# A change to a kernel

A Trainium2 kernel in raw Bass. Each change is traced through the code before it is run; then its result is given, and at the end why.

## The inputs

From the reference program:

~~~python
D_MODEL = 1024
BATCH = 1
SEQ = 256
DEPTH = 1
MEM_LEN = 256
HEAD_DIM = 64
LRU_WIDTH = D_MODEL // 2
LRU_BLOCKS = 8
LRU_BLOCK_W = LRU_WIDTH // LRU_BLOCKS
CONV_W = 4
LRU_C = 8.0
MOBA_HEADS = 4
MOBA_WIDTH = MOBA_HEADS * HEAD_DIM
MOBA_BLOCK = 256
MOBA_TOPK = 3
Q_CHUNK = 128
MEM_HEADS = 4
MEM_WIDTH = MEM_HEADS * HEAD_DIM
MIX_WIDTH = LRU_WIDTH + MOBA_WIDTH + MEM_WIDTH
IN_WIDTH = 2 * LRU_WIDTH + 3 * MOBA_WIDTH + MEM_WIDTH
D_FF = ((8 * D_MODEL // 3 + 127) // 128) * 128
NORM_EPS = 1e-6
DEPTH_2 = 2
CHUNK = 64
Q_BLOCK = 128
EPS = 1e-6
MAX_OFFSET = 4096
HG_HEADS = 4
HG_DK = 128
HG_DV = 128
HG_WIDTH = HG_HEADS * HG_DV
MLA_HEADS = 8
MLA_NOPE = 64
MLA_ROPE = 32
MLA_V = 64
MLA_Q_LORA = 384
MLA_KV_LORA = 256
MLA_DQK = MLA_NOPE + MLA_ROPE
MLA_WIDTH = MLA_HEADS * MLA_V
ROPE_BASE = 10000.0
N_EXPERTS = 16
N_GROUPS = 4
EXPERTS_PER_GROUP = N_EXPERTS // N_GROUPS
TOPK_GROUPS = 1
TOP_K = 2
D_EXPERT = 512
IN_COLS = int(sum(IN_SIZES))
_drawn_inputs = setup_inputs
def setup_inputs(seed=0):
    out = dict(first_inputs(seed))
    for name, value in second_inputs(seed + 1).items():
        if name != "x":
            out[name + "_2"] = value
    return out
def setup_inputs(seed=0):
    import zlib
    import numpy as np
    out = dict(_drawn_inputs(seed))
    spreads = {}
    factors = {'ffn1_norm': 3.167,
     'mix_norm': 4.784,
     'mem_norm': 8.0,
     'lru_a_b': 27.211,
     'lru_x_b': 21.348,
     'moba_q_norm': 6.528,
     'moba_k_norm': 4.124,
     'mem_q_norm': 5.165,
     'mem_k_norm': 8.0,
     'ffn2_norm': 3.191,
     'norm1_g_2': 4.068,
     'hg_lb_logits_2': 4.631,
     'hg_norm_g_2': 29.069,
     'q_norm_g_2': 21.704,
     'kv_norm_g_2': 19.268,
     'final_g_2': 8.724,
     'lru_conv_b': 3.359,
     'norm2_g_2': 8.0,
     'router_bias_2': 8.0}
    for name, (base, spread) in spreads.items():
        noise = np.random.default_rng([zlib.crc32(name.encode()), seed]).standard_normal(out[name].shape)
        drawn = base * np.exp(spread * noise) if base else spread * noise
        out[name] = __import__('jax').numpy.asarray(drawn.astype(out[name].dtype))
    for name, factor in factors.items():
        out[name] = (out[name] * factor).astype(out[name].dtype)
    return out
~~~

## The kernel

This version passes the check below. Parts that the changes do not touch are left out, as marked.

~~~python
from contextlib import ExitStack
import numpy as np
import concourse.bass as bass
from concourse import mybir
F32 = mybir.dt.float32
F32R = mybir.dt.float32r
I32 = mybir.dt.int32
U8 = mybir.dt.uint8
ALU = mybir.AluOpType
ACT = mybir.ActivationFunctionType
AX = mybir.AxisListType
P = 128
SEQ = 256
T = SEQ // P
D = 1024
KC = D // P
# ... lines 17 to 22 left out
LAYERS = 2
HGH, DK = 4, 128
QL, KVL, ROPE, NOPE, MV = 384, 256, 32, 64, 64
MH = 8
DQK = NOPE + ROPE
NE, NG, EPG, DE = 16, 4, 4, 512
CHUNK = 64
FB = 256
RING = 6
TILE = 2048
LEVELS = [1, 2, 4, 8, 16, 32, 64, 128]
NEG = -1.0e30
MISC = QL + KVL + ROPE
ADA = 6 * D
ADA_SLABS = ADA // FB
def ffn_pos(n, kind, c):
    if kind == "down":
        return 3 * n - 1 if c == n - 1 else 3 * c + 4
    off = {"gate": 0, "up": 1}[kind]
    return off if c == 0 else 3 * c - 1 + off
def build(nc, a):
    ctx = ExitStack()
    with ctx:
        def sb(name, shape, dt=F32):
            return ctx.enter_context(nc.sbuf_tensor("sb_" + name, shape, dt))
        def sem(name):
# ... lines 49 to 58 stand in the diff
        ones = sb("ones", [P, P])
        pcol = sb("pcol", [P, 2, P])
        abcol = sb("abcol", [P, LAYERS, 48])
        modc = sb("modc", [P, LAYERS, 48])
        scol = sb("scol", [P, LAYERS, 2, KC])
        csilu = sb("csilu", [P, KC])
        stat = sb("stat", [P, 8, 32])
# ... lines 66 to 76 left out
        combT = sb("combT", [NE, SEQ])
# ... lines 78 to 81 left out
        arena_at = nc.sbuf_base
        arena = sb("arena", [P, 25600])
        def view(at, *shape):
            n = int(np.prod(shape))
            assert at + n <= 25600, (at, shape)
            v = arena[:, at:at + n]
            if len(shape) == 2:
                v = v.rearrange("p (a b) -> p a b", b=shape[1])
            if len(shape) == 3:
                v = v.rearrange("p (a b c) -> p a b c", b=shape[1], c=shape[2])
# ... lines 92 to 100 stand in the diff
        memx = view(19456, T, D)
        memT = view(21504, KC, SEQ)
        qk4 = view(6144, 4, 512)
        qkT = view(8192, 4, 2, SEQ)
# ... lines 105 to 124 left out
        prod = view(12800, T, HGH, P)
# ... lines 126 to 143 left out
        vh = xn[:, 1, :].rearrange("p (t c) -> p t c", t=T)
        cb = view(0, NE, SEQ)
# ... lines 146 to 154 stand in the diff
        put = rounded("put", 16896, 2, SEQ)
        ye_parts = rounded("ye_parts", 17408, 2, D)
        before = view(22400, P)
# ... lines 158 to 161 left out
        acc = bank[0:4]
        two = [b[:, :].rearrange("p (a c) -> p a c", a=2) for b in bank]
        rows, row_loads = {}, []
        def param(tile, name, ap, n):
            at = sum(v[2] for v in rows.values() if v[0] == tile)
# ... lines 167 to 191 left out
        def col(name, i=0, n=1):
            tile, at, _ = rows[name]
            return pcol[:, tile, at + i:at + i + n]
        stream, place, total = [], {}, 0
# ... lines 196 to 249 left out
        ring_full = [sem(f"ring_full{i}") for i in range(RING)]
        tiles_used = sem("tiles_used")
# ... lines 252 to 259 left out
        SLOT_COUNTS = dict(
            act=(("xg_act", NE), ("pos_out", NE // 2), ("ye_hi", NE)),
            pe=(("pos_turned", 1), ("gathered", 2 * NE), ("weights", NE // 2), ("pos_bc", NE // 2), ("scattered", NE)),
            v=(("pick", NE // 2), ("posT", 1), ("xg_dve", NE), ("w_next", NE // 2), ("w_slot", NE // 2),
# ... lines 264 to 269 stand in the diff
        @block.sync
        def _(sp):
            sp.dma_start(x[:, :, :], a["x"][0].rearrange("(t p) d -> p t d", p=P)).then_inc(s["x_in"], 16)
            def load(pos, src, i=0):
                if not (isinstance(i, int) and pos < RING):
                    sp.wait_ge(tiles_used, RING * i + (pos - RING + 1))
                n, k = src.shape[2], src.shape[1]
                dst = ring[:, pos % RING, 0:n * k].rearrange("p (k n) -> p k n", k=k)
                sp.dma_start(dst, src).then_inc(ring_full[pos % RING], 16)
            for entry in stream:
# ... lines 280 to 283 left out
                _, n, gate, up, down = entry
                def step(i, c, first=False):
                    load(pos + ffn_pos(n, "gate", c), gate(i, c), i)
                    load(pos + ffn_pos(n, "up", c), up(i, c), i)
                    if not first:
                        load(pos + 3 * (c - 1) + 4, down(i, c - 1), i)
                j0, turns = loop_shape(n)
# ... lines 291 to 301 left out
        def _(pool):
# ... lines 303 to 317 left out
            pool.affine_select(out=ident[:, :], in_=ident[:, :], compare_op=ALU.not_equal, fill=1.0,
                               base=0, pattern=[[-1, P]], channel_multiplier=1).then_inc(s["ident"], 1)
# ... lines 320 to 328 left out
            for t in range(T):
                ins = pool.affine_select(out=dist[:, t, :], in_=dist[:, t, :], compare_op=ALU.is_ge, fill=-NEG,
                                         base=t * P, pattern=[[-1, SEQ]], channel_multiplier=1)
# ... lines 332 to 347 left out
            pool.wait_ge(s["csilu"], 1)
            for l in range(LAYERS):
# ... lines 350 to 381 stand in the diff
                pool.iota(slot_col[:, 0:1], [[0, 1]], base=0, channel_multiplier=1, allow_small_or_imprecise_dtypes=True)
                link(pool.memset(before, 1.0))
                pool.affine_select(out=before, in_=before, compare_op=ALU.is_ge, fill=0.0, base=-1,
                                   pattern=[[1, P]], channel_multiplier=-1).then_inc(s["slot_patterns"], 1)
                pool.wait_ge(s["xn_hi"], l + 1)
                pool.tensor_tensor(xn_parts[:, 1], xn[:, :, :], xn_parts[:, 0].bitcast(F32), ALU.subtract)\
                    .then_inc(s["xn_lo"], 1)
            pool.dma_start(fin[:, :], a["final_g_2"].partition_broadcast(P)).then_inc(s["final_in"], 16)
        @block.scalar
        def _(act):
            A = act.activation
            def used(name):
                act.wait_ge(tiles_used, place[name] + 1)
            def root(run):
                act.wait_ge(s["ms"], run)
                A(stat[:, 2, :], stat[:, 1, :], ACT.Sqrt).then_inc(s["root"], 1)
            def turn(run, dst, scale, bias):
                act.wait_ge(s["xnT"], run)
                for k in range(KC // 2):
                    src = bank[4 + k // 2][:, (k % 2) * SEQ:(k % 2 + 1) * SEQ]
                    ins = A(dst[:, k, :], src, ACT.Identity, scale=scale(k), bias=bias(k) if bias else 0.0)
                ins.then_inc(s["hT_act"], 1)
            def swiglu(name, n, base):
                pos = place[name]
                def step(i, c, late=True):
                    j = 2 * i + c
                    p = c % 2
                    act.wait_ge(tiles_used, RING * i + (pos + (0 if c == 0 else 3 * c - 1) + 1))
                    if late:
                        act.wait_ge(s["hidden"], j + (base - 1))
                    A(small_a[:, p, :], bank[4 + 2 * p][:, :], ACT.Silu).then_inc(s["silu"], 1)
                j0, turns = loop_shape(n)
                for c in range(j0):
                    step(0, c, base + c >= 2)
# ... lines 416 to 421 stand in the diff
                def step(i, c):
                    p = c % 2
                    act.wait_ge(tiles_used, 2 * RING * i + (pos0 + expert_pos("up", c) + 1))
                    if c >= 2:
                        act.wait_ge(s["hidden"], 4 * i + (base + c - 1))
                    A(small_a[:, p, 0:2 * P], bank[4 + p][:, 0:2 * P], ACT.Silu).then_inc(s["silu"], 1)
                def gathered(i, g):
                    for r in (0, 2):
                        act.wait_ge(s["gathered"], 4 * i + (32 * l + 4 * g + r + 1))
                        for k in (2 * r, 2 * r + 1):
                            ins = A(hT[:, k, :], bank[6][:, (k % 2) * SEQ:(k % 2 + 1) * SEQ], ACT.Identity,
                                    scale=scol[:, l, 1, k:k + 1], bias=modc[:, l, 24 + k:25 + k])
                        ins.then_inc(s["xg_act"], 1)
                def ye(i, e):
                    act.wait_ge(tiles_used, 2 * RING * i + (pos0 + expert_pos("down", 2 * e + 1) + 1))
# ... lines 437 to 439 left out
                    for half in range(2):
                        ins = A(ye_parts[:, 0, half * 512:(half + 1) * 512], bank[6 + half][:, :], ACT.Copy,
                                scale=w_slot[:, e % 2:e % 2 + 1])
# ... lines 443 to 472 left out
            def gain(name, off=0):
                return lambda k: col(name, off + k)
# ... lines 475 to 477 left out
            act.wait_ge(s["pcol"], 1)
            A(csilu[:, :], col("c", 0, KC), ACT.Silu).then_inc(s["csilu"], 1)
            act.wait_ge(s["small_in"], 1)
# ... lines 481 to 493 stand in the diff
            root(next(roots))
            turn(3, hT, gain("mix"), None)
# ... lines 496 to 505 left out
            A(v2[:, 0], two[0], ACT.Copy).then_inc(s["moba_v"], 1)
# ... lines 507 to 519 left out
            A(lt[:, :, :], lt[:, :, :], ACT.Sqrt, scale=2.0).then_inc(s["lru_mult"], 1)
# ... lines 521 to 535 left out
            act.wait_ge(s["att_pv"], 1)
            A(mixT[:, 4:6, :], two[4], ACT.Copy)
# ... lines 538 to 545 stand in the diff
                turn(5 + 2 * l, hT, lambda k: scol[:, l, 0, k:k + 1], lambda k: modc[:, l, k:k + 1])
                for n in range(2):
# ... lines 548 to 578 left out
                for n, L in enumerate(LEVELS):
# ... lines 580 to 589 left out
                    sb_ = scan_b[:, :].rearrange("p (m two c) -> p m two c", two=2, c=L)
# ... lines 591 to 597 left out
                for t in range(T):
                    act.wait_ge(s["mla_max"], T * l + t + 1)
                    for r in range(8 * t, 8 * t + 8):
                        ins = A(mlp_p[:, r, :], mlp_p[:, r, :], ACT.Exp, bias=stat[:, 4, r:r + 1],
                                scale=DQK ** -0.5, accum_out=stat[:, 5, r:r + 1])
# ... lines 603 to 618 left out
                A(rt[:, 0, :], bank[0][:, 0:T * NE], ACT.Sigmoid).then_inc(s["scores"], 1)
                A(xn_parts[:, 0], xn[:, :, :], ACT.Copy).then_inc(s["xn_hi"], 1)
                act.wait_ge(s["overflow"], run)
# ... lines 622 to 628 stand in the diff
                    swiglu(f"moe.{l}", 2 * NE, base)
                    if l < LAYERS - 1:
# ... lines 631 to 636 left out
        def _(pe):
            mm, tr = pe.matmul, pe.transpose
            def landed(pos, i=0):
                pe.wait_ge(ring_full[pos % RING], 16 * i + 16 * (pos // RING + 1))
            def turn(run):
                pe.wait_ge(s["xn"], run)
                for k in range(KC):
                    for t in range(T):
                        ins = tr(bank[4 + k // 2][:, (k % 2) * SEQ + t * P:(k % 2) * SEQ + (t + 1) * P],
# ... lines 646 to 652 stand in the diff
                landed(pos)
                w = slot_view(pos, FB)
# ... lines 655 to 658 left out
                ins.then_inc(tiles_used, 1)
            def by_token(name, out, lhs=None, n=FB):
# ... lines 661 to 668 left out
                ins.then_inc(tiles_used, 1)
# ... lines 670 to 679 left out
            def swiglu(name, n, base):
                pos = place[name]
                def first(i, c, late=True):
                    j, p = 2 * i + c, c % 2
                    if late:
                        pe.wait_ge(s["hidden"], j + (base - 1))
                    for b in range(2):
                        at = pos + (0 if c == 0 else 3 * c - 1) + b
                        landed(at, i)
                        w = slot_view(at, FB)
                        for jj in range(2):
                            for k in range(KC):
                                ins = mm(bank[4 + 2 * p + b][:, jj * SEQ:(jj + 1) * SEQ], w[:, k, jj * P:(jj + 1) * P],
                                         hT[:, k, :], start=k == 0, stop=k == KC - 1)
                        ins.then_inc(tiles_used, 1)
                def second(i, c, at, start=False, stop=False):
                    pe.wait_ge(s["hidden"], 2 * i + (c + base + 1))
                    h = small_b[:, c % 2, :].rearrange("p (k s) -> p k s", k=2)
                    rows_product(pos + at, h, acc, start, stop, i)
                j0, turns = loop_shape(n)
                first(0, 0, base >= 2)
                for c in range(1, j0):
                    first(0, c, base + c >= 2)
                    second(0, c - 1, 3 * (c - 1) + 4, start=c == 1)
                with pe.Fori(0, turns) as i:
                    for c in (j0, j0 + 1):
# ... lines 706 to 711 stand in the diff
                comb = rt[:, 15, :].rearrange("p (t e) -> p t e", t=T)
                def first(i, c):
                    p = c % 2
                    if c % 4 == 0:
                        pe.wait_ge(s["xg_act"], 2 * i + (16 * l + c // 2 + 2))
                        pe.wait_ge(s["xg_dve"], 2 * i + (16 * l + c // 2 + 2))
                    if c >= 2:
                        pe.wait_ge(s["hidden"], 4 * i + (base + c - 1))
                    xg = hT[:, :, (c % 4 // 2) * P:(c % 4 // 2 + 1) * P]
                    for b, kind in enumerate(("gate", "up")):
                        at = pos0 + expert_pos(kind, c)
                        landed(at, 2 * i)
                        w = slot_view(at, FB)
                        for jj in range(2):
                            for k in range(KC):
                                ins = mm(bank[4 + p][:, (2 * b + jj) * P:(2 * b + jj + 1) * P], w[:, k, jj * P:(jj + 1) * P],
                                         xg[:, k, :], start=k == 0, stop=k == KC - 1)
                        ins.then_inc(tiles_used, 1)
                def second(i, c):
                    if c % 2 == 0 and c:
                        pe.wait_ge(s["ye_hi"], 2 * i + (16 * l + c // 2))
                        pe.wait_ge(s["ye_lo"], 2 * i + (16 * l + c // 2))
                    pe.wait_ge(s["hidden"], 4 * i + (base + c + 1))
                    at = pos0 + expert_pos("down", c)
                    landed(at, 2 * i)
                    w = slot_view(at, 1024)
                    for kk in range(2):
                        for half in range(2):
                            ins = mm(bank[6 + half][:, :], small_b[:, c % 2, kk * P:(kk + 1) * P],
                                     w[:, kk, half * 512:(half + 1) * 512],
                                     start=c % 2 == 0 and kk == 0, stop=c % 2 == 1 and kk == 1)
                    ins.then_inc(tiles_used, 1)
# ... lines 744 to 813 left out
                pe.wait_ge(s["xn_lo"], l + 1)
# ... lines 815 to 818 left out
                with pe.Fori(0, NE // 2 - 2) as i:
                    pair(i, 1)
                pair(0, NE // 2 - 1, last=True)
# ... lines 822 to 828 stand in the diff
                ins.then_inc(s["ada_sum"], 1)
# ... lines 830 to 834 left out
            pe.wait_ge(s["ident"], 1)
            pe.wait_ge(s["rows_in"], 16 * N_ROW_DMA)
            for t in range(2):
                tr(bank[0][:, t * P:(t + 1) * P], prow[:, t, :], ident[:, :])
            for l in range(LAYERS):
# ... lines 840 to 849 stand in the diff
            pe.wait_ge(s["mod"], 1)
            turn(2)
            have_hT(2)
# ... lines 853 to 914 left out
            pe.wait_ge(s["mix_lru"], 1)
# ... lines 916 to 923 stand in the diff
            for l in range(LAYERS):
                run = l + 1
                turn(5 + 2 * l)
# ... lines 927 to 1074 left out
                pe.wait_ge(s["gbc"], 2 * l + 2)
                full = pe.value_load(overflow[0:1, 0:1], min_val=0, max_val=1)
# ... lines 1077 to 1091 stand in the diff
                            pe.sem_inc(s[name], n)
                with pe.Else():
                    sparse(l)
        @block.vector
        def _(v):
# ... lines 1097 to 1101 left out
            ts, tt, stt, cp = v.tensor_scalar, v.tensor_tensor, v.scalar_tensor_tensor, v.tensor_copy
            M, AD = ALU.mult, ALU.add
            def used(name):
                v.wait_ge(tiles_used, place[name] + 1)
            roots = [0]
            def inverse_root(n, width):
                roots[0] += 1
                ts(stat[:, 1, 0:n], stat[:, 0, 0:n], 1.0 / width, EPS, M, AD).then_inc(s["ms"], 1)
# ... lines 1110 to 1124 left out
            def turn(run, dst, scale, bias):
                v.wait_ge(s["xnT"], run)
                for k in range(KC // 2, KC):
                    src = bank[4 + k // 2][:, (k % 2) * SEQ:(k % 2 + 1) * SEQ]
                    if bias:
                        ins = ts(dst[:, k, :], src, scale(k), bias(k), M, AD)
                    else:
                        ins = ts(dst[:, k, :], src, scale(k), None, M)
                ins.then_inc(s["hT_dve"], 1)
            def gain(name, off=0):
                return lambda k: col(name, off + k)
            def swiglu(name, n, base, weighted=""):
                pos = place[name]
                def step(i, c, late=True):
                    j, p = 2 * i + c, c % 2
                    v.wait_ge(s["silu"], j + (base + 1))
                    v.wait_ge(tiles_used, RING * i + (pos + (0 if c == 0 else 3 * c - 1) + 2))
                    if late:
                        v.wait_ge(tiles_used, RING * i + (pos + 3 * (c - 2) + 4 + 1))
                    if not weighted:
                        tt(small_b[:, p, :], small_a[:, p, :], bank[5 + 2 * p][:, :], M).then_inc(s["hidden"], 1)
                    else:
                        tt(ep[:, p, :], small_a[:, p, :], bank[5 + 2 * p][:, :], M).then_inc(s["unweighted" + weighted], 1)
                        v.wait_ge(s["unweighted" + weighted], j + 1)
                        e = cb[:, bass.ds(i + c // 2, 1), :].broadcast_to([P, 2, SEQ])
                        tt(small_b[:, p, :].rearrange("p (k s) -> p k s", k=2),
                           ep[:, p, :].rearrange("p (k s) -> p k s", k=2), e, M).then_inc(s["hidden"], 1)
                j0, turns = loop_shape(n)
                for c in range(j0):
                    step(0, c, c >= 2)
                with v.Fori(0, turns) as i:
# ... lines 1156 to 1161 stand in the diff
                slots = slot_no.rearrange("p (t e) -> p t e", t=T)
                def step(i, c):
                    p = c % 2
                    v.wait_ge(s["silu"], 4 * i + (base + c + 1))
                    if c >= 2:
                        v.wait_ge(tiles_used, 2 * RING * i + (pos0 + expert_pos("down", c - 2) + 1))
                    tt(small_b[:, p, 0:2 * P], small_a[:, p, 0:2 * P], bank[4 + p][:, 2 * P:4 * P], M)\
                        .then_inc(s["hidden"], 1)
# ... lines 1170 to 1273 left out
            cp(abcol[:, :, :].rearrange("p a b -> p (a b)"), bank[1][:, 0:LAYERS * 48]).then_inc(s["pcol"], 1)
            v.wait_ge(s["pcol"], 1)
# ... lines 1276 to 1280 left out
            tt(lruc[:, 1, :], lruc[:, 0, :], col("lam", 0, 4), ALU.max).then_inc(s["small_in"], 1)
# ... lines 1282 to 1291 left out
            for n, quarter in ((0, 0.25), (1, 0.0)):
                link(ts(rope_t[:, 2], rope_t[:, 1], 1 / two_pi, quarter, M, AD))
                link(cp(rope_t[:, 3].bitcast(I32), rope_t[:, 2]))
                link(cp(rope_t[:, 2], rope_t[:, 3].bitcast(I32)))
                link(stt(rope_t[:, 4], rope_t[:, 2], -c1, rope_t[:, 1], M, AD))
                link(stt(rope_t[:, 5], rope_t[:, 2], -c2, rope_t[:, 4], M, AD))
# ... lines 1298 to 1304 stand in the diff
            tt(lbc[:, 2, :], lbc[:, 2, :], lbc[:, 4, :], M)
            link(tt(lbc[:, 3, :], lbc[:, 3, :], lbc[:, 4, :], M))
# ... lines 1307 to 1316 left out
            for n in range(19, 2, -2):
                link(stt(lruc[:, 5, :], lruc[:, 5, :], 1.0 / n, lruc[:, 4, :], AD, M))
            link(stt(lruc[:, 6, :], lruc[:, 5, :], 1.0, lruc[:, 3, :], AD, M))
            link(ts(lruc[:, 7, :], lruc[:, 0, :], 0.0, None, ALU.max))
# ... lines 1321 to 1327 stand in the diff
            ts(rank[:, :], iot[:, 1, 0:NE], -1.0, float(NE), M, AD)
            link(tt(iot[:, 2, :], iot[:, 0, :], iot[:, 1, :], ALU.bitwise_xor))
# ... lines 1330 to 1339 left out
            v.wait_ge(s["mem_in"], 16)
# ... lines 1341 to 1347 stand in the diff
            turn(2, memT, gain("mem"), None)
            normalise(x, xn).then_inc(s["xn"], 1)
            used("mem_kv0")
            cp(qk4[:, 3, :], bank[0][:, :]).then_inc(s["mem_k"], 1)
# ... lines 1352 to 1405 left out
            ts(stat[:, 4, 8:16], stat[:, 7, 8:16], -HD ** -0.5, None, M).then_inc(s["att_max"], 1)
# ... lines 1407 to 1424 left out
            used("w_out3")
# ... lines 1426 to 1433 stand in the diff
            for l in range(LAYERS):
                run = l + 1
# ... lines 1436 to 1483 left out
                for t in range(T):
                    q1, q2 = q96[:, t, :, NOPE:NOPE + half], q96[:, t, :, NOPE + half:DQK]
                    cb_ = cos[:, t:t + 1, :].broadcast_to([P, MH, half])
                    sb_ = sin[:, t:t + 1, :].broadcast_to([P, MH, half])
# ... lines 1488 to 1636 left out
                tt(r(15), r(13), mx.unsqueeze(2).broadcast_to([P, T, NE]), M).then_inc(s["combine"], 1)
                v.wait_ge(s["counts"], run)
                link(v.tensor_reduce(rt[:, 5, 0:1], bank[1][:, 2 * NE:3 * NE], AX.X, ALU.max))
                ts(overflow[:, 0:1], rt[:, 5, 0:1], float(P), None, ALU.is_gt).then_inc(s["overflow"], 1)
# ... lines 1641 to 1643 left out
                v.wait_ge(s["pos"], run)
                full = v.value_load(overflow[0:1, 0:1], min_val=0, max_val=1)
# ... lines 1646 to 1658 stand in the diff
                        for name, n in SLOT_COUNTS["v"]:
                            v.sem_inc(s[name], n)
# ... lines 1661 to 1666 left out
            tt(xn[:, :, :], xn[:, :, :], fin[:, :].unsqueeze(1).broadcast_to([P, T, D]), M).then_inc(s["out_ready"], 1)
# ... lines 1668 to 1685 left out
~~~

## The check

Each version is built for the chip and then run in the instruction-level simulator with its race detector on. The run must end, and the outputs must be finite and agree with the reference within bounds. A version can fail by a data race, a semaphore race, a deadlock, NaN or inf, wrong values, a read of memory that it has not written, or a refusal by the build. The simulator fills memory that was never written with NaN and refuses most reads of bytes that still belong to an earlier tile.

## Change 1, to the kernel above

~~~diff
--- before.py
+++ after.py
@@ -49,10 +49,13 @@
             return ctx.enter_context(nc.semaphore(name))
         bank = [ctx.enter_context(nc.psum_tensor(f"bank{i}", [P, 512], F32)) for i in range(8)]
         x = sb("x", [P, T, D])
+        hT_at = nc.sbuf_base
         hT = sb("hT", [P, KC, SEQ])
         xn = sb("xn", [P, T, D])
+        ring_at = nc.sbuf_base
         ring = sb("ring", [P, RING, TILE])
         small_a = sb("small_a", [P, 2, 512])
+        small_b_at = nc.sbuf_base
         small_b = sb("small_b", [P, 2, 512])
         gbc = sb("gbc", [P, D])
         ident = sb("ident", [P, P])
@@ -92,9 +95,20 @@
             if len(shape) == 4:
                 v = v.rearrange("p (a b c d) -> p a b c d", b=shape[1], c=shape[2], d=shape[3])
             return v
-        prow = view(12000, 2, P)
-        abrow = view(12256, LAYERS, P)
-        iot = view(12512, 3, P).bitcast(I32)
+        def rounded(name, at, *shape):
+            assert at + int(np.prod(shape)) <= 25600
+            return nc.alloc_sbuf_tensor_at("sb_" + name, [P, *shape], F32R, offset=arena_at + 4 * at)
+        def over(name, at, *shape):
+            return nc.alloc_sbuf_tensor_at("sb_" + name, [P, *shape], F32R, offset=at)
+        w_hi = rounded("w_hi", 10240, 2, TILE)
+        w_lo = over("w_lo", ring_at, RING, TILE)
+        hT_hi = over("hT_hi", hT_at, KC, SEQ)
+        hT_lo = rounded("hT_lo", 14336, KC, SEQ)
+        hid_hi = over("hid_hi", small_b_at, 2, 512)
+        hid_lo = rounded("hid_lo", 16384, 2, 512)
+        prow = view(17408, 2, P)
+        abrow = view(17664, LAYERS, P)
+        iot = view(17920, 3, P).bitcast(I32)
         ada_acc = view(0, ADA_SLABS, FB)
         ada_w = view(6144, 2, KC, FB)
         mixT = view(0, KC, SEQ)
@@ -146,9 +160,6 @@
         sel = view(4096, NE, P)
         ep = view(6144, 2, 512)
         rt = view(7168, 16, T * NE)
-        def rounded(name, at, *shape):
-            assert at + int(np.prod(shape)) <= 25600
-            return nc.alloc_sbuf_tensor_at("sb_" + name, [P, *shape], F32R, offset=arena_at + 4 * at)
         xn_parts = rounded("xn_parts", 8192, 2, T, D)
         pos_bc = view(12288, NE, SEQ)
         pick = rounded("pick", 16384, T, 2, P)
@@ -264,6 +275,9 @@
                ("put", NE), ("ye_lo", NE)))
         def expert_pos(kind, j):
             return ffn_pos(2 * NE, kind, j)
+        def ring_tile(buf, pos, kind):
+            w = buf[:, pos % buf.shape[1], :]
+            return w.rearrange("p (k n) -> p k n", n=kind)
         def loop_shape(n):
             j0 = 3 if n % 2 else 2
             return j0, (n - j0) // 2
@@ -350,32 +364,32 @@
                 if l:
                     pool.wait_ge(s["x"], 2)
                 w = a["ada_w_2"][l].rearrange("(k p) n -> p k n", p=P)
-                ada_base = l * ADA_SLABS
+                pairs = ADA_SLABS // 2
                 def slab_load(n, b):
                     pool.dma_start(ada_w[:, b], w[:, :, bass.ds(n * FB, FB)]).then_inc(s[f"ada_in{b}"], 16)
-                def slab(i, b, more):
-                    n = 2 * i + b
-                    pool.wait_ge(s[f"ada_in{b}"], 16 * i + 16 * (l * ADA_SLABS // 2 + 1))
-                    base = 4 * (ada_base + b)
-                    wv = ada_w[:, b]
+                def even_slab(i, more):
+                    pool.wait_ge(s["ada_in0"], 16 * i + 16 * (l * pairs + 1))
+                    base = 4 * l * pairs
+                    wv = ada_w[:, 0]
                     c_b = csilu[:, :].unsqueeze(2).broadcast_to([P, KC, FB])
                     pool.tensor_tensor(wv, wv, c_b, ALU.mult).then_inc(s["ada_chain"], 1)
-                    pool.wait_ge(s["ada_chain"], 8 * i + base + 1)
+                    pool.wait_ge(s["ada_chain"], 4 * i + base + 1)
                     pool.tensor_tensor(wv[:, 0:4], wv[:, 0:4], wv[:, 4:8], ALU.add).then_inc(s["ada_chain"], 1)
-                    pool.wait_ge(s["ada_chain"], 8 * i + base + 2)
+                    pool.wait_ge(s["ada_chain"], 4 * i + base + 2)
                     pool.tensor_tensor(wv[:, 0:2], wv[:, 0:2], wv[:, 2:4], ALU.add).then_inc(s["ada_chain"], 1)
-                    pool.wait_ge(s["ada_chain"], 8 * i + base + 3)
-                    pool.tensor_tensor(ada_acc[:, bass.ds(n, 1), :], wv[:, 0:1], wv[:, 1:2], ALU.add).then_inc(s["ada_chain"], 1)
+                    pool.wait_ge(s["ada_chain"], 4 * i + base + 3)
+                    pool.tensor_tensor(ada_acc[:, bass.ds(2 * i, 1), :], wv[:, 0:1], wv[:, 1:2], ALU.add)\
+                        .then_inc(s["ada_chain"], 1)
                     if more:
-                        pool.wait_ge(s["ada_chain"], 8 * i + base + 4)
-                        slab_load(n + 2, b)
-                for b in range(2):
-                    slab_load(b, b)
-                with pool.Fori(0, ADA_SLABS // 2 - 1) as i:
-                    slab(i, 0, True)
-                    slab(i, 1, True)
-                slab(ADA_SLABS // 2 - 1, 0, False)
-                slab(ADA_SLABS // 2 - 1, 1, False)
+                        pool.wait_ge(s["ada_chain"], 4 * i + base + 4)
+                        slab_load(2 * i + 2, 0)
+                        pool.wait_ge(s["ada_dve"], KC * i + KC * (l * pairs + 1))
+                        slab_load(2 * i + 3, 1)
+                slab_load(0, 0)
+                slab_load(1, 1)
+                with pool.Fori(0, pairs - 1) as i:
+                    even_slab(i, True)
+                even_slab(pairs - 1, False)
             for l in range(LAYERS):
                 pool.wait_ge(s["x"], 4 + 2 * l)
                 pool.iota(slot_row, [[1, P]], base=0, channel_multiplier=0, allow_small_or_imprecise_dtypes=True)
@@ -416,6 +430,48 @@
                 with act.Fori(0, turns) as i:
                     step(i, j0)
                     step(i, j0 + 1)
+            def turn_parts(run, scale):
+                act.wait_ge(s["xnT"], run)
+                for k in range(KC):
+                    ins = A(hT_hi[:, k, :], bank[4 + k // 2][:, (k % 2) * SEQ:(k % 2 + 1) * SEQ], ACT.Copy, scale=scale(k))
+                    if k % 2:
+                        ins.then_inc(s["hT_hi"], 1)
+            def ffn(name, n, base):
+                pos0 = place[name]
+                def split(i, q):
+                    act.wait_ge(ring_full[(pos0 + q) % RING], 16 * i + 16 * ((pos0 + q) // RING + 1))
+                    if q >= 2:
+                        act.wait_ge(tiles_used, RING * i + (pos0 + q - 1))
+                    for half in range(2):
+                        c = slice(half * TILE // 2, (half + 1) * TILE // 2)
+                        A(w_hi[:, q % 2, c], ring[:, (pos0 + q) % RING, c], ACT.Copy).then_inc(s["w_hi"], 1)
+                def silu(i, c):
+                    p = c % 2
+                    act.wait_ge(tiles_used, RING * i + (pos0 + ffn_pos(n, "gate", c) + 1))
+                    if base + c >= 2:
+                        act.wait_ge(s["hidden"], 2 * i + (base + c - 1))
+                    A(small_a[:, p, :], bank[4 + 2 * p][:, :], ACT.Silu).then_inc(s["silu"], 1)
+                def hidden(i, c):
+                    act.wait_ge(s["product"], 2 * i + (base + c + 1))
+                    A(hid_hi[:, c % 2, :], small_a[:, c % 2, :], ACT.Copy).then_inc(s["hid_hi"], 1)
+                def step(i, c):
+                    q = ffn_pos(n, "gate", c)
+                    split(i, q)
+                    hidden(i, c - 1)
+                    split(i, q + 1)
+                    split(i, q + 2)
+                    silu(i, c)
+                split(0, 0)
+                split(0, 1)
+                silu(0, 0)
+                j0, turns = loop_shape(n)
+                for c in range(1, j0):
+                    step(0, c)
+                with act.Fori(0, turns) as i:
+                    step(i, j0)
+                    step(i, j0 + 1)
+                hidden(0, n - 1)
+                split(0, 3 * n - 1)
             def sparse(l):
                 pos0 = place[f"moe.{l}"]
                 base = 2 * (DFF // FB) + 2 * NE * l
@@ -481,13 +537,13 @@
             A(lruc[:, 2, :], lruc[:, 1, :], ACT.Exp, scale=-1.0)
             A(lbc[:, 2, :], lbc[:, 0, :], ACT.Exp)
             A(lbc[:, 3, :], lbc[:, 1, :], ACT.Exp).then_inc(s["small_exp"], 1)
-            act.wait_ge(s["angles"], 1)
+            act.wait_ge(s["small_in"], 2)
             A(rope_t[:, 10], rope_t[:, 8], ACT.Sin)
             A(rope_t[:, 11], rope_t[:, 9], ACT.Sin).then_inc(s["sincos"], 1)
-            turn(1, hT, gain("ffn1"), None)
+            turn_parts(1, gain("ffn1"))
             root(next(roots))
             n1 = DFF // FB
-            swiglu("ffn1", n1, 0)
+            ffn("ffn1", n1, 0)
             turn(2, memT, gain("mem"), None)
             used("mem_kv1")
             A(v2[:, 1], two[1], ACT.Copy).then_inc(s["mem_v"], 1)
@@ -538,8 +594,8 @@
             act.wait_ge(s["att_pv"], 2)
             A(mixT[:, 6:8, :], two[0], ACT.Copy).then_inc(s["mix_heads"], 1)
             root(next(roots))
-            turn(4, hT, gain("ffn2"), None)
-            swiglu("ffn2", n1, n1)
+            turn_parts(4, gain("ffn2"))
+            ffn("ffn2", n1, n1)
             for l in range(LAYERS):
                 run = l + 1
                 root(next(roots))
@@ -622,7 +678,7 @@
                 full = act.value_load(overflow[0:1, 0:1], min_val=0, max_val=1)
                 base = 2 * n1 + 2 * NE * l
                 with act.If(full):
-                    act.wait_ge(s[f"combine_bc.{l}"], 1)
+                    act.wait_ge(s[f"full_pe.{l}"], 2)
                     for n in range(4):
                         ins = A(cb[:, 2 * n:2 * n + 2, :], two[n], ACT.Copy)
                     ins.then_inc(s[f"cb_act.{l}"], 1)
@@ -646,7 +702,7 @@
                                  xn[:, t, k * P:(k + 1) * P], ident[:, :])
                 ins.then_inc(s["xnT"], 1)
             def have_hT(run):
-                pe.wait_ge(s["hT_act"], run)
+                pe.wait_ge(s["hT_act"], run - (2 if run > 4 else 1))
                 pe.wait_ge(s["hT_dve"], run)
             def by_feature(name, out):
                 pos = place[name]
@@ -706,6 +762,47 @@
                         first(i, c)
                         second(i, c - 1, 3 * (c - 1) + 4)
                 second(0, n - 1, 3 * n - 1, stop=True)
+            PARTS = ((0, 0), (0, 1), (1, 0))
+            def ffn(name, n, base):
+                pos0 = place[name]
+                h_parts = (hT_hi, hT_lo)
+                hid_parts = (hid_hi, hid_lo)
+                def parts(i, q, kind):
+                    pe.wait_ge(s["w_lo"], RING * i + (3 * base + q + 1))
+                    return ring_tile(w_hi, q, kind), ring_tile(w_lo, pos0 + q, kind)
+                def first(i, c):
+                    p = c % 2
+                    if base + c >= 2:
+                        pe.wait_ge(s["hidden"], 2 * i + (base + c - 1))
+                    for b, kind in enumerate(("gate", "up")):
+                        w = parts(i, ffn_pos(n, kind, c), FB)
+                        for jj in range(2):
+                            for k in range(KC):
+                                for m, (wp, hp) in enumerate(PARTS):
+                                    ins = mm(bank[4 + 2 * p + b][:, jj * SEQ:(jj + 1) * SEQ], w[wp][:, k, jj * P:(jj + 1) * P],
+                                             h_parts[hp][:, k, :], start=k == 0 and m == 0, stop=k == KC - 1 and m == 2)
+                        ins.then_inc(tiles_used, 1)
+                def second(i, c, start=False, stop=False):
+                    pe.wait_ge(s["hidden"], 2 * i + (base + c + 1))
+                    w = parts(i, 3 * n - 1 if stop else 3 * c + 4, 1024)
+                    for kk in range(2):
+                        for t in range(T):
+                            for m, (hp, wp) in enumerate(PARTS):
+                                h = hid_parts[hp][:, c % 2, kk * SEQ + t * P:kk * SEQ + (t + 1) * P]
+                                for half in range(2):
+                                    ins = mm(acc[2 * t + half][:, :], h, w[wp][:, kk, half * 512:(half + 1) * 512],
+                                             start=start and kk == 0 and m == 0, stop=stop and kk == 1 and m == 2)
+                    ins.then_inc(tiles_used, 1)
+                first(0, 0)
+                j0, turns = loop_shape(n)
+                for c in range(1, j0):
+                    first(0, c)
+                    second(0, c - 1, start=c == 1)
+                with pe.Fori(0, turns) as i:
+                    for c in (j0, j0 + 1):
+                        first(i, c)
+                        second(i, c - 1)
+                second(0, n - 1, stop=True)
             def sparse(l):
                 pos0 = place[f"moe.{l}"]
                 base = 2 * (DFF // FB) + 2 * NE * l
@@ -822,7 +919,8 @@
                 second(0, 2 * NE - 1)
                 scatter(0, NE - 1)
             def ada_columns(l):
-                pe.wait_ge(s["ada_chain"], 4 * ADA_SLABS * (l + 1))
+                pe.wait_ge(s["ada_chain"], 4 * (ADA_SLABS // 2) * (l + 1))
+                pe.wait_ge(s["ada_dve"], KC * (ADA_SLABS // 2) * (l + 1))
                 for c in range(48):
                     ins = mm(bank[4][:, c:c + 1], ada_acc[:, c // 2, (c % 2) * P:(c % 2 + 1) * P], ones[:, 0:1],
                              start=True, stop=True)
@@ -840,10 +938,9 @@
                 ins = tr(bank[1][:, l * 48:(l + 1) * 48], abrow[0:48, l, :], ident[0:48, 0:48])
             ins.then_inc(s["prowT"], 1)
             turn(1)
-            have_hT(1)
-            pe.wait_ge(s["pcol"], 1)
+            pe.wait_ge(s["hT_dve"], 1)
             n1 = DFF // FB
-            swiglu("ffn1", n1, 0)
+            ffn("ffn1", n1, 0)
             pe.wait_ge(s["ones"], 1)
             pe.wait_ge(s["x"], 1)
             ada_columns(0)
@@ -916,8 +1013,8 @@
             for n in range(4):
                 rows_product(place[f"w_out{n}"], mixT[:, 2 * n:2 * n + 2, :], acc, n == 0, n == 3)
             turn(4)
-            have_hT(4)
-            swiglu("ffn2", n1, n1)
+            pe.wait_ge(s["hT_dve"], 4)
+            ffn("ffn2", n1, n1)
             pe.wait_ge(s["x"], 3)
             ada_columns(1)
             pe.wait_ge(s["mod"], 2)
@@ -1077,15 +1174,15 @@
                 base = 2 * n1 + 2 * NE * l
                 with pe.If(full):
                     for t in range(T):
-                        ins = tr(bank[1][0:NE, t * P:(t + 1) * P], rt[:, 15, t * NE:(t + 1) * NE], ident[:, :])
-                    ins.then_inc(s[f"combineT.{l}"], 1)
-                    pe.wait_ge(s[f"combT.{l}"], 1)
+                        ins = tr(bank[2][0:NE, t * P:(t + 1) * P], rt[:, 15, t * NE:(t + 1) * NE], ident[:, :])
+                    ins.then_inc(s[f"full_pe.{l}"], 1)
+                    pe.wait_ge(s[f"full_dve.{l}"], 1)
                     for e in range(NE):
                         ins = mm(bank[e // 2][:, (e % 2) * SEQ:(e % 2 + 1) * SEQ], sel[0:NE, e, :], combT[:, :],
                                  start=True, stop=True)
-                    ins.then_inc(s[f"combine_bc.{l}"], 1)
+                    ins.then_inc(s[f"full_pe.{l}"], 1)
                     pe.wait_ge(s[f"cb_act.{l}"], 1)
-                    pe.wait_ge(s[f"cb_dve.{l}"], 1)
+                    pe.wait_ge(s[f"full_dve.{l}"], 2)
                     swiglu(f"moe.{l}", 2 * NE, base)
                     if l < LAYERS - 1:
                         for name, n in SLOT_COUNTS["pe"]:
@@ -1156,6 +1253,68 @@
                     step(i, j0)
                     step(i, j0 + 1)
                 v.wait_ge(tiles_used, pos + 3 * n)
+            def turn_parts(run, split_run, scale):
+                for k in range(KC):
+                    if k % 2 == 0:
+                        v.wait_ge(s["hT_hi"], 4 * split_run + k // 2 + 1)
+                    ins = stt(hT_lo[:, k, :], bank[4 + k // 2][:, (k % 2) * SEQ:(k % 2 + 1) * SEQ], scale(k),
+                              hT_hi[:, k, :].bitcast(F32), M, ALU.subtract)
+                ins.then_inc(s["hT_dve"], 1)
+            def ffn(name, n, base):
+                pos0 = place[name]
+                def split(i, q):
+                    for half in range(2):
+                        v.wait_ge(s["w_hi"], 2 * RING * i + (2 * (3 * base + q) + half + 1))
+                        c = slice(half * TILE // 2, (half + 1) * TILE // 2)
+                        slot = (pos0 + q) % RING
+                        ins = tt(w_lo[:, slot, c], ring[:, slot, c], w_hi[:, q % 2, c].bitcast(F32), ALU.subtract)
+                    ins.then_inc(s["w_lo"], 1)
+                def product(i, c):
+                    p = c % 2
+                    v.wait_ge(s["silu"], 2 * i + (base + c + 1))
+                    v.wait_ge(tiles_used, RING * i + (pos0 + ffn_pos(n, "up", c) + 1))
+                    tt(small_a[:, p, :], small_a[:, p, :], bank[5 + 2 * p][:, :], M).then_inc(s["product"], 1)
+                def hidden(i, c):
+                    p = c % 2
+                    v.wait_ge(s["hid_hi"], 2 * i + (base + c + 1))
+                    tt(hid_lo[:, p, :], small_a[:, p, :], hid_hi[:, p, :].bitcast(F32), ALU.subtract).then_inc(s["hidden"], 1)
+                def ada(i, m, ks):
+                    before = KC * (ADA_SLABS // 2 * l + m)
+                    if ks[0] == 0:
+                        v.wait_ge(s["ada_in1"], 32 * i + 16 * (ADA_SLABS // 2 * l + m + 1))
+                    to = ada_acc[:, bass.ds(4 * i + (2 * m + 1), 1), :]
+                    for k in ks:
+                        if k:
+                            v.wait_ge(s["ada_dve"], 2 * KC * i + (before + k))
+                            ins = stt(to, ada_w[:, 1, k:k + 1, :], csilu[:, k:k + 1], to, M, AD)
+                        else:
+                            ins = ts(to, ada_w[:, 1, 0:1, :], csilu[:, 0:1], None, M)
+                        ins.then_inc(s["ada_dve"], 1)
+                def step(i, c):
+                    q = ffn_pos(n, "gate", c)
+                    split(i, q)
+                    product(i, c - 1)
+                    ada(i, c - 1, range(0, 2))
+                    split(i, q + 1)
+                    hidden(i, c - 1)
+                    ada(i, c - 1, range(2, 4))
+                    split(i, q + 2)
+                    ada(i, c - 1, range(4, KC))
+                l = base // n
+                split(0, 0)
+                split(0, 1)
+                j0, turns = loop_shape(n)
+                for c in range(1, j0):
+                    step(0, c)
+                with v.Fori(0, turns) as i:
+                    step(i, j0)
+                    step(i, j0 + 1)
+                product(0, n - 1)
+                hidden(0, n - 1)
+                split(0, 3 * n - 1)
+                for m in (n - 1, n):
+                    ada(0, m, range(KC))
+                v.wait_ge(tiles_used, pos0 + 3 * n)
             def sparse(l):
                 pos0 = place[f"moe.{l}"]
                 base = 2 * (DFF // FB) + 2 * NE * l
@@ -1298,7 +1457,7 @@
                 link(stt(rope_t[:, 6], rope_t[:, 2], -c3, rope_t[:, 5], M, AD))
                 link(ts(rope_t[:, 7], rope_t[:, 6], quarter * two_pi, 3.1415925, AD, ALU.min))
                 link(ts(rope_t[:, 8 + n], rope_t[:, 7], -3.1415925, None, ALU.max))
-            cp(stat[:, 6, 0:1], stat[:, 7, 0:1]).then_inc(s["angles"], 1)
+            cp(stat[:, 6, 0:1], stat[:, 7, 0:1]).then_inc(s["small_in"], 1)
             v.wait_ge(s["small_exp"], 1)
             link(tt(lbc[:, 4, :], lbc[:, 2, :], lbc[:, 3, :], AD))
             link(v.reciprocal(lbc[:, 4, :], lbc[:, 4, :]))
@@ -1321,7 +1480,7 @@
             link(stt(lruc[:, 5, :], lruc[:, 6, :], 2.0, lruc[:, 7, :], M, AD))
             ts(lruc[:, 8, :], lruc[:, 5, :], -LRU_C, None, M)
             link(ts(lruc[:, 9, :], lruc[:, 5, :], LRU_C, None, M))
-            turn(1, hT, gain("ffn1"), None)
+            turn_parts(1, 0, gain("ffn1"))
             v.wait_ge(s["patterns"], 1)
             v.wait_ge(s["ident"], 1)
             scale = DK ** -0.5
@@ -1341,7 +1500,7 @@
             v.wait_ge(s["xnT"], 1)
             normalise(memx, xn).then_inc(s["xn"], 1)
             n1 = DFF // FB
-            swiglu("ffn1", n1, 0)
+            ffn("ffn1", n1, 0)
             add_to_x(0.5)
             v.wait_ge(s["x"], 1)
             modulation(0)
@@ -1426,8 +1585,8 @@
             add_to_x(1.0)
             v.wait_ge(s["x"], 2)
             normalise(x, xn).then_inc(s["xn"], 1)
-            turn(4, hT, gain("ffn2"), None)
-            swiglu("ffn2", n1, n1)
+            turn_parts(4, 1, gain("ffn2"))
+            ffn("ffn2", n1, n1)
             add_to_x(0.5)
             v.wait_ge(s["x"], 3)
             modulation(1)
@@ -1646,13 +1805,14 @@
                 base = 2 * n1 + 2 * NE * l
                 with v.If(full):
                     cp(sel[0:NE, :, :], ident[0:NE, 0:NE].unsqueeze(2).broadcast_to([NE, NE, P]))
-                    v.wait_ge(s[f"combineT.{l}"], 1)
-                    cp(combT[:, :], bank[1][0:NE, 0:SEQ]).then_inc(s[f"combT.{l}"], 1)
-                    v.wait_ge(s[f"combine_bc.{l}"], 1)
+                    v.wait_ge(s[f"full_pe.{l}"], 1)
+                    cp(combT[:, :], bank[2][0:NE, 0:SEQ]).then_inc(s[f"full_dve.{l}"], 1)
+                    v.wait_ge(s[f"full_pe.{l}"], 2)
                     for n in range(4, 8):
                         ins = cp(cb[:, 2 * n:2 * n + 2, :].rearrange("p a b -> p (a b)"), bank[n][:, :])
-                    ins.then_inc(s[f"cb_dve.{l}"], 1)
-                    v.wait_ge(s[f"cb_dve.{l}"], 1)
+                    ins.then_inc(s[f"full_dve.{l}"], 1)
+                    v.wait_ge(s[f"full_dve.{l}"], 2)
+                    v.wait_ge(s["xn_lo"], run)
                     v.wait_ge(s[f"cb_act.{l}"], 1)
                     swiglu(f"moe.{l}", 2 * NE, base, f".{l}")
                     if l < LAYERS - 1:
~~~

### Trace

1. Hunks in order.
 - Allocation: `hT_at`, `ring_at`, `small_b_at` record SBUF bases.
 - Arena: F32R handles `w_hi`, `hT_lo`, `hid_lo` in the arena; `w_lo`, `hT_hi`, `hid_hi` over `ring`, `hT`, `small_b`; `prow`, `abrow`, `iot` move to 17408 onward. `rounded` moves up.
 - `ring_tile` is added.
 - Pool: only even ada slabs; chain counts halve; odd slabs are loaded for VectorE, gated by `ada_dve`.
 - ScalarE: `turn_parts`, `ffn`; semaphores `hT_hi`, `w_hi`, `hid_hi`, `silu`; `angles` becomes `small_in` 2; `full_pe` replaces `combine_bc`.
 - TensorE: `have_hT` offset, `ffn` with three products, new ada waits, dropped `pcol` wait, bank 2 in place of bank 1 for the combine transpose.
 - VectorE: `turn_parts`, `ffn` with `w_lo`, `product`, `hidden`, `ada_dve`; full-branch semaphores; a wait on `xn_lo`.

2. Arena placement in words. `ada_acc` 0..6144, `ada_w` 6144..10240, `w_hi` 10240..14336, `hT_lo` 14336..16384, `hid_lo` 16384..17408, `prow` 17408..17664, `abrow` ..17920, `iot` ..18304, `memx` 19456..21504, `memT` ..23552. These are disjoint. Other views made in the left-out lines cannot be tested. The arena does not grow. The old `prow` at 12000 would have lain inside `w_hi`, which accounts for the move. Overlay sizes match: `hT` 8x256, `ring` 6x2048, `small_b` 2x512.

3. Tile order. DFF = 2816, so n = 11, j0 = 3, turns = 4. Gate c is at 3c-1 (0 for c=0), up c at 3c (1 for c=0), down c-1 at 3c+1, last down at 32. `step(c)` splits 3c-1, 3c, 3c+1; TensorE consumes the same three in that order. c=1: 2,3,4. c=3, i=2 (real c=7): 8,9,10 plus 12 = 20,21,22. c=10: 29,30,31, then 32. The loop advances by 6, keeping q%2 and the ring slot fixed.

4. Can `w_hi` be overwritten early? ScalarE waits `tiles_used >= pos0+q-1`, which is tile q-2 consumed, the previous holder of `w_hi[q%2]`. In ffn2, q=0 and 1 have no such wait, but `act.wait_ge(s["xnT"], 4)` precedes, and TensorE program order places all ffn1 and mix matmuls before `turn(4)`; VectorE's earlier arena work precedes its `xn` increment. Closed.

5. Split counts. ScalarE increments `w_hi` twice a tile; VectorE waits 2(3base+q)+half+1 with 12 per turn. Tile 32 of ffn1, q=8+... last outside the loop: 2*32+2 = 66, equal to 33 tiles. ffn2 starts at 2*33+1 = 67. TensorE's `w_lo` wait is 3base+q+1, 34 for ffn2's first. `w_lo` is written in place over `ring` by the instruction that reads it, same addresses element for element; ScalarE's read of that half precedes through `w_hi`. SP reloads only after `tiles_used`. Data landing reaches VectorE through ScalarE's `ring_full` wait.

6. Hidden chain. Silu(c) writes `small_a[p]` after `hidden >= base+c-1`, i.e. hidden(c-2) finished. Product(c) waits `silu` and the up tile. ScalarE's hidden waits `product`; VectorE's waits `hid_hi`, so its same-engine read of `small_a` after its own product is covered by a semaphore round trip.
 Is `hid_hi[c%2]` still read by TensorE's second(c-2)? That uses tile 3c-2 and finishes at pos0+3c-1. ScalarE before hidden(c) passed split(3c+2), which waits pos0+3c+1. For c=10 the last split was 31, waiting pos0+30, against the needed pos0+29. Closed. `hid_lo` follows via `hid_hi`.

7. Deadlock over one step, c=1. ScalarE split(2) needs tile 0; TensorE takes 0 and 1 after both engines' first splits. Silu(0) needs tile 0; VectorE product(0) needs tile 1; ScalarE hidden(0) follows; split(3) needs tile 1; split(4) needs tile 2 (gate 1), ready. Middle c: split(3c) needs tile 3c-2 = down(c-2), whose hidden was made in step c-1; split(3c+1) needs gate c, whose split is already done and whose bank needs hidden(c-2). Last: split(32) needs tile 30, up 10, ahead of second(9). No cycle.

8. PSUM. Gate/up banks 4+2p and 5+2p: first(c) waits `hidden` base+c-1, after silu(c-2) and product(c-2) read them. Each jj group starts once at k=0, m=0 and finishes before the other starts; the Trainium skill (PSUM page) says a first matmul clears the whole bank's bits, harmless to a finished group. `second` holds one open group per bank acc[0..3], started only at c=0, kk=0, m=0 and stopped at kk=1, m=2. `turn_parts`: VectorE reads bank 4+k//2 after `hT_hi` 4*split_run+k//2+1, which ScalarE posts after the odd k, so they sit on different banks.

9. Removed waits on TensorE. `pcol` guarded banks 0 and 1; `hT_dve` 1 comes from VectorE after its own `wait_ge(s["pcol"], 1)`. `hT_hi` is covered through VectorE. `have_hT`: runs 2 and 3 need `hT_act` 1 and 2; run 5 needs 3. Two turns no longer increment it, so this matches.

10. Ada. Pool: 12 pairs, chain 4 each, 48 per layer; TensorE waits 48(l+1) and `ada_dve` 96(l+1). VectorE covers m=0,1, then 2..9, then 10, 11. Slab index 4i+2m+1: m=3, i=3 gives 19; m=11 gives 23. Pool reloads half 1 after `ada_dve` 8(i+12l+1), VectorE waits `ada_in1` 16(12l+m+1): each side waits only on the other's prior work. Every k>0 waits for the previous accumulate, which the VectorE page's warning about same-engine reads demands. `csilu` reaches VectorE through Pool's wait and the DMA. In layer 1 the loads follow `x` 2, after `mixT` and `qkT` are read.

11. Operands. The new F32R matmul inputs are all written through F32R handles by ScalarE or VectorE; `ACT.Copy` with a column scale appears already in `ye`. `stt` has at most one PSUM tensor. Pool touches no PSUM. Splitting in high and low parts with three products drops only the low-low term, a small error.

12. Full branch. `full_pe` 1, `full_dve` 1, `full_pe` 2, `full_dve` 2 alternate strictly. Bank 2 is read into `combT` before `full_dve` 1 lets the broadcasts overwrite it. Earlier users of bank 2 are in left-out lines. `xn_lo` run is posted by Pool unconditionally. `small_in` has VectorE as its one visible producer, values 1 then 2, in order.

13. Semaphore declarations stand in left-out lines; net growth visible is about one. Nothing printed refuses it. No fault follows from the printed lines. The riskiest access is ScalarE's unguarded-looking write of `hid_hi[c%2]`, closed by the earlier `act.wait_ge(tiles_used, RING * i + (pos0 + q - 1))`. Remaining doubt is in unseen arena views and the semaphore total. The forecast is a pass.

Verdict before the run: it passes the check (chance of passing: 82 in 100).

### Result

The version passed the check.

## Why change 1 passed

A near version was refused by the build:

~~~text
ValueError: I-589: Engine Pool is invalid for TensorScalarPtr instruction. Must be DVE. A scalar_tensor_tensor runs only on the Vector engine (DVE), and the compiler refuses the program. Use nc.vector.scalar_tensor_tensor
  line 1828, in kernel: build(nc, args)
  line 317, in build: @block.gpsimd
  line 392, in _: slab(i, 0, True)
  line 380, in slab: ins = pool.scalar_tensor_tensor(part, ada_w[:, b, k], csilu[:, k:k + 1], part, ALU.mult, ALU.add)
~~~

From that version to this one (the hunks that bear on the fault; 6 others are left out):

~~~diff
--- before.py
+++ after.py
@@ -36,5 +36,4 @@
 ADA = 6 * D
 ADA_SLABS = ADA // FB
-ADA_OPS = KC + 1
 def ffn_pos(n, kind, c):
     if kind == "down":
@@ -113,5 +112,4 @@
         ada_acc = view(0, ADA_SLABS, FB)
         ada_w = view(6144, 2, KC, FB)
-        ada_part = view(18304, 2, FB)
         mixT = view(0, KC, SEQ)
         memx = view(19456, T, D)
@@ -367,31 +365,30 @@
                     pool.wait_ge(s["x"], 2)
                 w = a["ada_w_2"][l].rearrange("(k p) n -> p k n", p=P)
-                ada_base = l * ADA_SLABS
+                pairs = ADA_SLABS // 2
                 def slab_load(n, b):
                     pool.dma_start(ada_w[:, b], w[:, :, bass.ds(n * FB, FB)]).then_inc(s[f"ada_in{b}"], 16)
-                def slab(i, b, more):
-                    n = 2 * i + b
-                    pool.wait_ge(s[f"ada_in{b}"], 16 * i + 16 * (l * ADA_SLABS // 2 + 1))
-                    base = ADA_OPS * (ada_base + b)
-                    part = ada_part[:, b]
-                    for k in range(KC):
-                        if k:
-                            pool.wait_ge(s["ada_chain"], 2 * ADA_OPS * i + (base + k))
-                            ins = pool.scalar_tensor_tensor(part, ada_w[:, b, k], csilu[:, k:k + 1], part, ALU.mult, ALU.add)
-                        else:
-                            ins = pool.tensor_scalar(part, ada_w[:, b, k], csilu[:, k:k + 1], None, ALU.mult)
-                        ins.then_inc(s["ada_chain"], 1)
-                    pool.wait_ge(s["ada_chain"], 2 * ADA_OPS * i + (base + KC))
-                    pool.tensor_copy(ada_acc[:, bass.ds(n, 1), :], part.unsqueeze(1)).then_inc(s["ada_chain"], 1)
+                def even_slab(i, more):
+                    pool.wait_ge(s["ada_in0"], 16 * i + 16 * (l * pairs + 1))
+                    base = 4 * l * pairs
+                    wv = ada_w[:, 0]
+                    c_b = csilu[:, :].unsqueeze(2).broadcast_to([P, KC, FB])
+                    pool.tensor_tensor(wv, wv, c_b, ALU.mult).then_inc(s["ada_chain"], 1)
+                    pool.wait_ge(s["ada_chain"], 4 * i + base + 1)
+                    pool.tensor_tensor(wv[:, 0:4], wv[:, 0:4], wv[:, 4:8], ALU.add).then_inc(s["ada_chain"], 1)
+                    pool.wait_ge(s["ada_chain"], 4 * i + base + 2)
+                    pool.tensor_tensor(wv[:, 0:2], wv[:, 0:2], wv[:, 2:4], ALU.add).then_inc(s["ada_chain"], 1)
+                    pool.wait_ge(s["ada_chain"], 4 * i + base + 3)
+                    pool.tensor_tensor(ada_acc[:, bass.ds(2 * i, 1), :], wv[:, 0:1], wv[:, 1:2], ALU.add)\
+                        .then_inc(s["ada_chain"], 1)
                     if more:
-                        pool.wait_ge(s["ada_chain"], 2 * ADA_OPS * i + (base + ADA_OPS))
-                        slab_load(n + 2, b)
-                for b in range(2):
-                    slab_load(b, b)
-                with pool.Fori(0, ADA_SLABS // 2 - 1) as i:
-                    slab(i, 0, True)
-                    slab(i, 1, True)
-                slab(ADA_SLABS // 2 - 1, 0, False)
-                slab(ADA_SLABS // 2 - 1, 1, False)
+                        pool.wait_ge(s["ada_chain"], 4 * i + base + 4)
+                        slab_load(2 * i + 2, 0)
+                        pool.wait_ge(s["ada_dve"], KC * i + KC * (l * pairs + 1))
+                        slab_load(2 * i + 3, 1)
+                slab_load(0, 0)
+                slab_load(1, 1)
+                with pool.Fori(0, pairs - 1) as i:
+                    even_slab(i, True)
+                even_slab(pairs - 1, False)
             for l in range(LAYERS):
                 pool.wait_ge(s["x"], 4 + 2 * l)
@@ -923,5 +920,6 @@
                 scatter(0, NE - 1)
             def ada_columns(l):
-                pe.wait_ge(s["ada_chain"], ADA_OPS * ADA_SLABS * (l + 1))
+                pe.wait_ge(s["ada_chain"], 4 * (ADA_SLABS // 2) * (l + 1))
+                pe.wait_ge(s["ada_dve"], KC * (ADA_SLABS // 2) * (l + 1))
                 for c in range(48):
                     ins = mm(bank[4][:, c:c + 1], ada_acc[:, c // 2, (c % 2) * P:(c % 2 + 1) * P], ones[:, 0:1],
@@ -1281,11 +1279,27 @@
                     v.wait_ge(s["hid_hi"], 2 * i + (base + c + 1))
                     tt(hid_lo[:, p, :], small_a[:, p, :], hid_hi[:, p, :].bitcast(F32), ALU.subtract).then_inc(s["hidden"], 1)
+                def ada(i, m, ks):
+                    before = KC * (ADA_SLABS // 2 * l + m)
+                    if ks[0] == 0:
+                        v.wait_ge(s["ada_in1"], 32 * i + 16 * (ADA_SLABS // 2 * l + m + 1))
+                    to = ada_acc[:, bass.ds(4 * i + (2 * m + 1), 1), :]
+                    for k in ks:
+                        if k:
+                            v.wait_ge(s["ada_dve"], 2 * KC * i + (before + k))
+                            ins = stt(to, ada_w[:, 1, k:k + 1, :], csilu[:, k:k + 1], to, M, AD)
+                        else:
+                            ins = ts(to, ada_w[:, 1, 0:1, :], csilu[:, 0:1], None, M)
+                        ins.then_inc(s["ada_dve"], 1)
                 def step(i, c):
                     q = ffn_pos(n, "gate", c)
                     split(i, q)
                     product(i, c - 1)
+                    ada(i, c - 1, range(0, 2))
                     split(i, q + 1)
                     hidden(i, c - 1)
+                    ada(i, c - 1, range(2, 4))
                     split(i, q + 2)
+                    ada(i, c - 1, range(4, KC))
+                l = base // n
                 split(0, 0)
                 split(0, 1)
@@ -1299,4 +1313,6 @@
                 hidden(0, n - 1)
                 split(0, 3 * n - 1)
+                for m in (n - 1, n):
+                    ada(0, m, range(KC))
                 v.wait_ge(tiles_used, pos0 + 3 * n)
             def sparse(l):
~~~

The easiest place to break is the engine that carries the ada product-and-sum. The near version gave Pool the per-column form: `ins = pool.scalar_tensor_tensor(part, ada_w[:, b, k], csilu[:, k:k + 1], part, ALU.mult, ALU.add)`. The build refused it with I-589, "Must be DVE". That rule comes from the message.

This version keeps only `tensor_tensor` on Pool, for even slabs: one multiply by `c_b`, then three halving adds. The fused form stands only in the VectorE block, for odd slabs: `ins = stt(to, ada_w[:, 1, k:k + 1, :], csilu[:, k:k + 1], to, M, AD)`.

Moving half the work makes two engines share `ada_w` and `ada_acc`. They take separate halves and alternate slabs. `pool.wait_ge(s["ada_dve"], KC * i + KC * (l * pairs + 1))` holds the reload of half 1 until all eight column operations of the previous odd slab are done. `v.wait_ge(s["ada_in1"], 32 * i + 16 * (ADA_SLABS // 2 * l + m + 1))` holds VectorE until the slab has landed. TensorE waits for 48 and 96 increments per layer. Each accumulate also waits for the one before it. Dropping any of these waits was not run.

On a chip. No chip run of this version is shown, and a pass in the simulator leaves that open.

The trace in hindsight. The forecast was right. Step 10 decided it: 12 pairs, 48 Pool increments and 96 VectorE increments a layer, slabs 19 and 23, and the two-way reload waits all recount correctly. Step 11 tested PSUM operands but never asked whether each operation may run on its engine, which is what the near version's refusal turned on. Steps 2, 12 and 13 left arena views, earlier users of bank 2 and the semaphore total to left-out lines. The pass settles that the build accepts the semaphore total and that the check found no conflict on the paths it ran. Whether the full branch ran is not shown.

To carry over. When a fused multiply-add is put on Pool, check that the build allows that operation there: `scalar_tensor_tensor` is VectorE only. When part of the work moves to VectorE instead, recount the waits that guard the shared buffers in both directions.
